# A change to a kernel

A Trainium2 kernel in Tile. Each change is traced through the code before it is run; then its result is given, and at the end why.

## The inputs

From the reference program:

~~~python
D_MODEL = 1024
BATCH = 1
SEQ = 512
DEPTH = 1
ML_HEADS = 4
ML_HEAD_DIM = 128
ML_WIDTH = ML_HEADS * ML_HEAD_DIM
ML_CHUNK = 128
CONV_WIDTH = 4
ATT_Q_HEADS = 8
ATT_KV_HEADS = 2
ATT_HEAD_DIM = 64
ATT_WIDTH = ATT_Q_HEADS * ATT_HEAD_DIM
ATT_KV_WIDTH = ATT_KV_HEADS * ATT_HEAD_DIM
WINDOW = 128
ROPE_THETA = 10000.0
D_MIX = ML_WIDTH + ATT_WIDTH
COL_SIZES = (2 * ML_WIDTH, ML_WIDTH, ML_WIDTH, ML_HEADS, ML_HEADS, ATT_WIDTH, ATT_KV_WIDTH, ATT_KV_WIDTH)
SPLIT_POINTS = tuple(sum(COL_SIZES[:i + 1]) for i in range(len(COL_SIZES) - 1))
D_IN_PROJ = sum(COL_SIZES)
N_GROUPS = 4
EXPERTS_PER_GROUP = 8
N_EXPERTS = N_GROUPS * EXPERTS_PER_GROUP
TOP_K_INNER = 2
D_EXPERT = 256
LN_EPS = 1e-5
ALPHA = (2.0 * DEPTH) ** 0.25
BETA = (8.0 * DEPTH) ** -0.25
kernel_name = "hymba_mlstm_swa_hiermoe_deepnorm"
~~~

The reference program's inputs, by name, type and shape:

~~~text
x: float32 [1, 512, 1024]
w_in: float32 [1, 1024, 2824]
conv_w: float32 [1, 4, 1024]
conv_b: float32 [1, 1024]
mlstm_gate_bias: float32 [1, 2, 4]
mlstm_norm_w: float32 [1, 512]
attn_sinks: float32 [1, 8]
w_out: float32 [1, 1024, 1024]
ln1_w: float32 [1, 1024]
ln1_b: float32 [1, 1024]
w_group_router: float32 [1, 1024, 4]
b_group_router: float32 [1, 4]
w_expert_router: float32 [1, 1024, 32]
b_expert_router: float32 [1, 32]
w_exp_gate: float32 [1, 32, 1024, 256]
w_exp_up: float32 [1, 32, 1024, 256]
w_exp_down: float32 [1, 32, 256, 1024]
ln2_w: float32 [1, 1024]
ln2_b: float32 [1, 1024]
~~~

## The kernel

This version passes the check below. Parts that the changes do not touch are left out, as marked.

~~~python
from itertools import chain
import numpy as np
import concourse.bass as bass
import concourse.tile as tile
from concourse import mybir
from concourse._compat import with_exitstack
from concourse.masks import make_identity
F32 = mybir.dt.float32
F32R = mybir.dt.float32r
BF16 = mybir.dt.bfloat16
F16 = mybir.dt.float16
I32 = mybir.dt.int32
U32 = mybir.dt.uint32
AF = mybir.ActivationFunctionType
OP = mybir.AluOpType
AX = mybir.AxisListType
ENG = mybir.EngineType
T = 512
DM = 1024
NCH = 4
P = 128
DIN = 2824
NE = 32
DE = 256
CAP = 64
NBLK = 48
ALPHA = 2.0 ** 0.25
EPS = 1e-5
BIG = 200000.0
SLOT = 1056
N0, NM, NR, NX = 12, 18, 10, 0
XPAIRS = 1
NV = 2
def ap_of(src, offset, dims):
    return bass.AP(tensor=src.tensor, offset=src.offset + offset, ap=dims)
@with_exitstack
def layer_kernel(ctx, tc, x, w_in, conv_w, conv_b, gate_bias, norm_w, sinks, w_out, ln1_w, ln1_b,
                 w_gr, b_gr, w_er, b_er, w_gate, w_up, w_down, ln2_w, ln2_b, cos_t, sin_t, out,
                 dbg=None):
    nc = tc.nc
    V, A, G, TE, SP = nc.vector, nc.scalar, nc.gpsimd, nc.tensor, nc.sync
    C = ctx.enter_context(tc.tile_pool(name="consts", bufs=1))
    W = ctx.enter_context(tc.tile_pool(name="small", bufs=2))
    PS = ctx.enter_context(tc.tile_pool(name="psum", bufs=1, space=bass.MemoryType.PSUM))
    DR = ctx.enter_context(tc.tile_pool(name="dram", bufs=1, space=bass.MemoryType.DRAM))
    ctx.enter_context(tc.manual_schedule(engines={ENG.SP}))
    pools = {}
    def open_pool(key, n, size, side):
        cm = tc.tile_pool(name=key, bufs=n, side=side, reuse_waits="tile")
        pools[key] = (cm, cm.__enter__(), size)
    def close_pool(key):
        pools.pop(key)[0].__exit__(None, None, None)
    def slot(name, dt=F32, pool="mix"):
        _, p_, n = pools[pool]
        return p_.tile([P, n], dt, tag="s", name=name)
    free = []
    def open_ring(key, n, side):
        open_pool(key, n, DM, side)
        free.extend([key] * n)
    def rslot(name):
        key = free.pop(0)
        return slot(name, pool=key)[:, :DM], key
    open_ring("ring0", N0, "left")
    open_pool("mix", NM, SLOT, "left")
    open_pool("wr", NR, SLOT, "left")
    open_pool("xt", 8, DM, "right")
    def bank(name, n=512, tag="m"):
        return PS.tile([P, n], F32, tag=tag, name=name, bufs={"m": 4, "t": 2, "pj": 2}[tag])
    def show(name, ap):
        if dbg is not None and name in dbg:
            SP.dma_start(dbg[name], ap)
    x2 = x.rearrange("b s d -> (b s) d")
    o2 = out.rearrange("b s d -> (b s) d")
    win = w_in[0]
    yd = DR.tile([2 * T, DM], F32, name="yd")
    COLS = [(2048, 264), (2312, 256), (2568, 256)] + [(256 * i, 256) for i in range(8)]
    raws = {}
    def load_w(i):
        c0, n = COLS[i]
        r = []
        for h in range(2):
            t = slot("wraw", pool="wr")[:, :4 * n].rearrange("p (j n) -> p j n", j=4)
            SP.dma_start(t, ap_of(win, h * 512 * DIN + c0, [[DIN, P], [P * DIN, 4], [1, n]]))
            r.append(t)
        raws[i] = r
    xc = []
    for c in range(NCH):
        t = slot("xc")[:, :DM]
        SP.dma_start(t, x2[c * P:(c + 1) * P])
        xc.append(t)
        if c == 0:
            load_w(0)
    ident = C.tile([P, P], F32, name="ident")
    make_identity(nc, ident)
    def bload(t, src, n):
        G.dma_start(t, ap_of(src, 0, [[0, P], [1, n]]))
        return t
    gbias = bload(C.tile([P, 8], F32, name="gbias"), gate_bias, 8)
    def par(*steps):
        steps = list(steps)
        while steps:
            for g in list(steps):
                if next(g, True):
                    steps.remove(g)
    def split(hi, lo, src, eng=V):
        A.activation(hi, src, AF.Copy)
        eng.tensor_tensor(lo, src, hi, op=OP.subtract)
    def mm3(o, lh, ll, rh, rl, start, stop):
        TE.matmul(o, lh, rh, start=start, stop=False)
        TE.matmul(o, ll, rh, start=False, stop=False)
        TE.matmul(o, lh, rl, start=False, stop=stop)
    def rsqrt(o, v, n):
        G.tensor_scalar(o, v, EPS, None, op0=OP.add)
        G.tensor_tensor(o, o, mhalf[:, 0:n], op=OP.pow)
    def ln_apply(xin, st, w, b, xo):
        mv = W.tile([P, 2], F32, name="lnmv")
        V.bn_aggr(mv, st)
        rs = W.tile([P, 1], F32, name="lnrs")
        rsqrt(rs, mv[:, 1:2], 1)
        for h in range(2):
            hs = slice(h * 512, (h + 1) * 512)
            V.scalar_tensor_tensor(xin[:, hs], xin[:, hs], mv[:, 0:1], w[:, hs], op0=OP.subtract,
                                   op1=OP.mult)
            V.scalar_tensor_tensor(xo[:, hs], xin[:, hs], rs, b[:, hs], op0=OP.mult, op1=OP.add)
    xh = [slot("xh", F32R, "xt").rearrange("p (j n) -> p j n", j=2) for _ in range(4)]
    xl = [slot("xl", F32R, "xt").rearrange("p (j n) -> p j n", j=2) for _ in range(4)]
    def x_t(c):
        for g in range(2):
            p_ = bank("xt", tag="t").rearrange("p (j n) -> p j n", j=4)
            for j in range(4):
                k = g * 4 + j
                TE.transpose(p_[:, j], xc[c][:, k * P:(k + 1) * P], ident)
            for h in range(2):
                q = g * 2 + h
                split(xh[q][:, :, c * P:(c + 1) * P], xl[q][:, :, c * P:(c + 1) * P],
                      p_[:, 2 * h:2 * h + 2])
    ws = {}
    def split_w(i):
        raw = raws.pop(i)
        n = COLS[i][1]
        r = []
        for h in range(2):
            hi = slot("wh", F32R, "wr")[:, :4 * n].rearrange("p (j n) -> p j n", j=4)
            lo = slot("wl", F32R, "wr")[:, :4 * n].rearrange("p (j n) -> p j n", j=4)
            split(hi, lo, raw[h])
            r.append((hi, lo))
        ws[i] = r
    def xs_mm(o, i, c):
        for j in range(8):
            hi, lo = ws[i][j // 4]
            cs = slice(c * P, (c + 1) * P)
            mm3(o, xh[j // 2][:, j % 2, cs], xl[j // 2][:, j % 2, cs], hi[:, j % 4], lo[:, j % 4],
                j == 0, j == 7)
    tq = {}
# ... lines 155 to 157 left out
    gates = C.tile([P, NCH, 8], F32, name="gates")
    def unit_att(i, c):
        n = COLS[i][1]
        off = [0, 264, 520][i]
        p_ = bank("pj", tag="pj")
        xs_mm(p_[:, :n], i, c)
        if i == 0:
            tq[c] = slot("tq")
            V.tensor_add(gates[:, c], p_[:, 0:8], gbias)
            A.copy(tq[c][:, 8:264], p_[:, 8:264])
        elif i == 1:
            A.copy(tq[c][:, off:off + n], p_[:, :n])
        else:
            A.copy(tq[c][:, off:648], p_[:, :648 - off])
            A.copy(av[:, c], p_[:, 648 - off:n])
    qk = [slot("qk")[:, :DM].rearrange("p (j n) -> p j n", j=2) for _ in range(4)]
    def qk_of(m):
        return qk[m // 2][:, m % 2]
    def unit_qk(m):
        i, half = 3 + m // 2, m % 2
        p_ = bank("pj", tag="pj")
        for j in range(8):
            hi, lo = ws[i][j // 4]
            a = hi[:, j % 4, half * P:(half + 1) * P]
            b = lo[:, j % 4, half * P:(half + 1) * P]
            mm3(p_, a, b, xh[j // 2][:, j % 2], xl[j // 2][:, j % 2], j == 0, j == 7)
        cv = slot("conv")
        acc, th = cv[:, 0:T], cv[:, T:2 * T]
        A.activation(acc, p_, AF.Identity, bias=cb[:, m:m + 1], scale=cw[:, 3, m:m + 1])
        for j in range(3):
            s = 3 - j
            V.scalar_tensor_tensor(acc[:, s:], p_[:, :T - s], cw[:, j, m:m + 1], acc[:, s:],
                                   op0=OP.mult, op1=OP.add)
        A.activation(th, acc, AF.Tanh, scale=0.5)
        V.scalar_tensor_tensor(qk_of(m), th, 1.0, acc, op0=OP.add, op1=OP.mult)
    va = [slot("va")[:, :2 * 516].rearrange("p (c h d) -> p c h d", c=2, h=4) for _ in range(2)]
    og = [slot("og")[:, :DM].rearrange("p (c n) -> p c n", c=2) for _ in range(2)]
    for t in va:
        V.memset(t[:, :, :, 128:129], 1.0)
    def unit_v(i, h):
        hf = i - 7
        p_ = bank("pj", tag="pj").rearrange("p (c n) -> p c n", c=2)
        for a in range(2):
            xs_mm(p_[:, a], i, 2 * h + a)
        A.copy(va[h][:, :, 2 * hf:2 * hf + 2, 0:128], p_.rearrange("p c (h d) -> p c h d", h=2))
    def unit_o(i, h):
        hf = i - 9
        hs = slice(hf * 256, (hf + 1) * 256)
        p_ = bank("pj", tag="pj").rearrange("p (c n) -> p c n", c=2)
        for a in range(2):
            xs_mm(p_[:, a], i, 2 * h + a)
        A.activation(og[h][:, :, hs], p_, AF.Tanh, scale=0.5)
        V.scalar_tensor_tensor(og[h][:, :, hs], og[h][:, :, hs], 1.0,
                               nw[:, None, hs].to_broadcast([P, 2, 256]), op0=OP.add, op1=OP.mult)
    kT = slot("kT")[:, :DM].rearrange("p (v n) -> p v n", v=2)
    attT = [slot("attT")[:, :DM].rearrange("p (c g n) -> p c g n", c=2, g=4) for _ in range(2)]
    rq, pr, den = {}, {}, {}
    def rope(c):
        s = slot("rope")
        rq[c] = s
        q4 = tq[c][:, 8:520].rearrange("p (h t d) -> p h t d", h=8, t=2)
        k4 = tq[c][:, 520:648].rearrange("p (h t d) -> p h t d", h=2, t=2)
        o4 = s[:, 0:512].rearrange("p (h t d) -> p h t d", h=8, t=2)
        rt = slot("rtmp")
        u4 = rt[:, 0:512].rearrange("p (h t d) -> p h t d", h=8, t=2)
        cs = cosd[:, c].rearrange("p (t d) -> p t d", t=2)
        sn = sind[:, c].rearrange("p (t d) -> p t d", t=2)
        G.tensor_mul(o4, q4, cs[:, None].to_broadcast([P, 8, 2, 32]))
        for t in range(2):
            G.tensor_mul(u4[:, :, t], q4[:, :, 1 - t], sn[:, None, t].to_broadcast([P, 8, 32]))
        G.tensor_add(o4, o4, u4)
        w4 = rt[:, 512:768].rearrange("p (a v t d) -> p a v t d", a=2, v=2, t=2)
        G.tensor_mul(w4[:, 0], k4, cs[:, None].to_broadcast([P, 2, 2, 32]))
        for t in range(2):
            G.tensor_mul(w4[:, 1, :, t], k4[:, :, 1 - t], sn[:, None, t].to_broadcast([P, 2, 32]))
        kr = s[:, 512:768].rearrange("p (v u d) -> p v u d", v=2, u=2)
        for u in range(2):
            G.tensor_add(kr[:, :, u], w4[:, 0].rearrange("p v t d -> p v (t d)"),
                         w4[:, 1].rearrange("p v t d -> p v (t d)"))
    def att_t(c):
        s = rq[c]
        p_ = bank("qt", tag="t").rearrange("p (j n) -> p j n", j=4)
        for j in range(4):
            TE.transpose(p_[:, j], s[:, j * P:(j + 1) * P], ident)
        A.copy(attT[c // 2][:, c % 2], p_)
        p2 = bank("kt", tag="t").rearrange("p (j n) -> p j n", j=4)
        for v in range(2):
            TE.transpose(p2[:, v], s[:, 512 + v * P:512 + (v + 1) * P], ident)
        A.copy(kT[:, :, c * P:(c + 1) * P], p2[:, 0:2])
    def att_s(c, v):
        if v == 0:
            pr[c] = slot("pr")[:, :DM].rearrange("p (h n) -> p h n", h=8)
            den[c] = W.tile([P, 5, 8], F32, name="den")
# ... lines 251 to 253 left out
        for a in range(2):
            for b in range(2):
                h = 4 * v + 2 * a + b
                rows = slice(64 * b, 64 * b + 64)
                o = pe[b][:, a] if c else pe[b][:, a, 1]
                TE.matmul(o, attT[c // 2][rows, c % 2, h // 2], kT[rows, v, k0:(c + 1) * P], start=True, stop=True)
        smv = sm.rearrange("p (a b) n -> p b a n", b=2)
        for b in range(2):
            if c:
                A.copy(smv[:, b], pe[b][:, :, 0])
            else:
                G.memset(smv[:, b], -1e30)
        for b in range(2):
# ... lines 267 to 282 left out
    def att_p(c, v):
        p_ = bank("pt", tag="t").rearrange("p (h n) -> p h n", h=4)
        for h in range(4):
            TE.transpose(p_[:, h], pr[c][:, 4 * v + h], ident)
        t = slot("pT")[:, :DM].rearrange("p (t h n) -> p t h n", t=2, h=4)
        pT[c, v] = t
        V.tensor_mul(t[:, 1], p_, triu[:, None].to_broadcast([P, 4, P]))
        if c:
            V.tensor_mul(t[:, 0], p_, kprev[:, None].to_broadcast([P, 4, P]))
    def att_o(c):
        p_ = bank("av")
        for t in ((0, 1) if c else (1,)):
            for v in range(2):
                TE.matmul(p_[64 * v:64 * v + 64], av[:, c - 1 + t, 64 * v:64 * v + 64],
                          pT[c, v][:, t].rearrange("p h n -> p (h n)"),
                          start=(t == 0 or c == 0), stop=(t == 1))
        A.copy(attT[c // 2][:, c % 2], p_.rearrange("p (g n) -> p g n", g=4))
    rows = slot("rows")
    lfp = rows[:, 768:896].rearrange("p (c h) -> p c h", c=NCH)
    ip = rows[:, 896:1024].rearrange("p (c h) -> p c h", c=NCH)
    V.memset(lfp, 0.0)
    V.memset(ip, 0.0)
    row = [rows[:, i * P:(i + 1) * P] for i in range(6)]
    mcol = C.tile([P, 4], F32, name="mcol")
    tok = C.tile([P, 4, NCH, 4], F32, name="tok")
    dec = C.tile([P, NCH, 4], F32, name="dec")
    V.memset(mcol, 0.0)
    def gates_lf():
        f = gates[:, :, 4:8]
        u = W.tile([P, NCH, 4], F32, name="glf")
        V.scalar_tensor_tensor(u, f, -1.0, f, op0=OP.mult, op1=OP.min)
        A.activation(u, u, AF.Exp)
        A.activation(u, u, AF.Ln, bias=1.0)
        V.scalar_tensor_tensor(lfp[:, :, 0:4], f, 0.0, u, op0=OP.min, op1=OP.subtract)
        V.tensor_copy(ip[:, :, 0:4], gates[:, :, 0:4])
    def gates_rows():
        l2 = lfp.rearrange("p c h -> p (c h)")
        p_ = bank("gr", tag="t")
# ... lines 321 to 334 left out
        V.tensor_tensor(ab, ab, cm, op=OP.add)
# ... lines 336 to 340 left out
    def gates_tok():
        p_ = bank("gt", tag="t").rearrange("p (q n) -> p q n", q=4)
        for q, r in enumerate((1, 3, 4, 5)):
            TE.transpose(p_[:, q], row[r], ident)
        V.tensor_copy(tok, p_.rearrange("p q (c h) -> p q c h", c=NCH)[:, :, :, 0:4])
        V.tensor_scalar(tok[:, 3], tok[:, 3], 0.25 * 128.0 ** -0.5, None, op0=OP.mult)
        p2 = bank("gd", tag="t")
        TE.matmul(p2[:, 0:P], mcol[:, 2:3].to_broadcast([P, P]), ident, start=True, stop=True)
        V.tensor_copy(dec, p2[:, 0:P].rearrange("p (c h) -> p c h", c=NCH)[:, :, 0:4])
    st = {}
    hml = {}
    def ml_w(c):
        p_ = bank("mw").rearrange("p (h n) -> p h n", h=4)
        TE.matmul(p_, identb, negm[:, None].to_broadcast([P, 4, P]), start=True, stop=False)
        for h in range(4):
            r = 32 * c + h
            TE.matmul(p_[:, h], ident[:, r:r + 1].to_broadcast([P, P]), row[2], start=False, stop=h == 3)
        st[c] = slot("st")[:, :DM].rearrange("p (t h n) -> p t h n", t=2, h=4)
        for h in range(4):
            A.activation(st[c][:, 0, h], p_[:, h], AF.Exp, bias=tok[:, 0, c, h:h + 1])
    def ml_s(c):
        p_ = bank("ms").rearrange("p (h n) -> p h n", h=4)
        cs = slice(c * P, (c + 1) * P)
# ... lines 364 to 373 left out
    def ml_n(c):
        cs = slice(c * P, (c + 1) * P)
# ... lines 376 to 380 left out
        sm = W.tile([P, 4, 4], F32, name="mls")
# ... lines 382 to 401 left out
        bs = W.tile([P, 4, 6], F32, name="mlb")
        mv = W.tile([P, 4, 2], F32, name="mlmv")
# ... lines 404 to 410 left out
    def ml_g(c):
        hc = hml[c // 2][:, c % 2].rearrange("p h d -> p (h d)")
        V.tensor_mul(hc, hc, og[c // 2][:, c % 2])
# ... lines 414 to 427 left out
    def part(e, i):
        src = (w_gate, w_up, w_down)[i // 2][0]
        a = src[e] if isinstance(e, int) else src[bass.ds(e, 1)].rearrange("o k n -> (o k) n")
        a = a.rearrange("(p j) n -> p j n", p=P)
        return a[:, i - 4] if i >= 4 else a[:, 4 * (i % 2):4 * (i % 2) + 4]
    def load_part(e, i):
        t, key = rslot("we")
        keys.append(key)
        if i < 4:
            t = t.rearrange("p (j n) -> p j n", j=4)
        SP.dma_start(t, part(e, i))
        return t
    keys = []
    def release(p, down):
        free.extend(keys[12 * p + 8:12 * p + 12] if down else keys[12 * p:12 * p + 8])
    loads = [(p, i, b) for p in range(16) for i in range(6) for b in range(2)]
    pairs = {p: ([], []) for p in range(16)}
    def prefetch(n):
        while loads and n > 0:
            p, i, b = loads.pop(0)
            pairs[p][b].append(load_part(2 * p + b, i))
            n -= 1
    def load_pair(es):
        r = ([], [])
        for i in range(6):
            for b in range(2):
                r[b].append(load_part(es[b], i))
        return r
    def need(i):
        if i not in raws:
            load_w(i)
        split_w(i)
# ... lines 460 to 467 left out
    identb = C.tile([P, P], BF16, name="identb")
    G.tensor_copy(identb, ident)
    onesb = C.tile([P, P], BF16, name="onesb")
    G.memset(onesb, 1.0)
    def tri(name, mult, op, dt=F32, val=1.0, fill=0.0):
        t = C.tile([P, P], F32, name=name) if dt == F32 else W.tile([P, P], F32, name="trif", bufs=1)
        G.memset(t, val)
        G.affine_select(t, t, pattern=[[mult, P]], compare_op=op, fill=fill, base=0,
                        channel_multiplier=-mult)
        if dt == F32:
            return t
        u = C.tile([P, P], dt, name=name)
        G.tensor_copy(u, t)
        return u
    sink = bload(C.tile([P, 8], F32, name="sink"), sinks, 8)
# ... lines 483 to 487 left out
    cw = C.tile([P, 4, 8], F32, name="cw")
    for j in range(4):
        G.dma_start(cw[:, j], ap_of(conv_w, j * DM, [[1, P], [P, 8]]))
    cb = C.tile([P, 8], F32, name="cb")
# ... lines 492 to 496 left out
    ntriu = C.tile([P, P], F32, name="ntriu")
    G.tensor_scalar(ntriu, triu, -1.0, None, op0=OP.mult)
    kprev = C.tile([P, P], F32, name="kprev")
# ... lines 500 to 502 left out
    rw = C.tile([P, 8, 36], F32, name="rw")
    G.dma_start(rw[:, :, 0:4], ap_of(w_gr, 0, [[4, P], [4 * P, 8], [1, 4]]))
    G.dma_start(rw[:, :, 4:36], ap_of(w_er, 0, [[32, P], [32 * P, 8], [1, 32]]))
    rb = C.tile([P, 36], F32, name="rb")
    G.dma_start(rb[:, 0:4], ap_of(b_gr, 0, [[0, P], [1, 4]]))
    G.dma_start(rb[:, 4:36], ap_of(b_er, 0, [[0, P], [1, 32]]))
    mhalf = C.tile([P, 4], F32, name="mhalf")
    G.memset(mhalf, -0.5)
    iot = C.tile([P, 2 * P], F32, name="iot")
    G.iota(iot, pattern=[[1, 2 * P]], base=0, channel_multiplier=0, allow_small_or_imprecise_dtypes=True)
    iot64 = C.tile([P, 7], F32, name="iot64")
    G.iota(iot64, pattern=[[64, 7]], base=64, channel_multiplier=0, allow_small_or_imprecise_dtypes=True)
    destc = C.tile([P, NCH, 2], F32, name="destc")
    G.iota(destc, pattern=[[P, NCH], [T, 2]], base=1, channel_multiplier=1,
           allow_small_or_imprecise_dtypes=True)
    zt = slot("zt")[:, :DM]
# ... lines 519 to 571 left out
    x1, x1h, x1l, amh, mlm, pys = [], [], [], {}, {}, {}
    def pair_of(d, c, name):
        if c // 2 not in d:
            d[c // 2] = [slot(name, F32R)[:, :DM].rearrange("p (c k n) -> p c k n", c=2, k=4)
                         for _ in range(2)]
        return [t[:, c % 2] for t in d[c // 2]]
    def att_split(c):
        hi, lo = pair_of(amh, c, "ams")
        split(hi, lo, attT[c // 2][:, c % 2])
    def ml_split(c):
        p_ = bank("mt", tag="t").rearrange("p (h n) -> p h n", h=4)
        for h in range(4):
            TE.transpose(p_[:, h], hml[c // 2][:, c % 2, h], ident)
        hi, lo = pair_of(mlm, c, "mls")
        split(hi, lo, p_)
    def out_mm(c, att, halves=(0, 1)):
        hi, lo = pair_of(amh if att else mlm, c, "")
        if att:
            pys[c] = [bank("py", tag="pj" if c == 2 else "m") for _ in range(2)]
        for h in halves:
            hs = slice(h * 512, (h + 1) * 512)
            for k in range(4):
                wh, wl = wos[4 * att + k]
                mm3(pys[c][h], hi[:, k], lo[:, k], wh[:, hs], wl[:, hs], bool(att) and k == 0,
                    not att and k == 3)
    def vec(name, src, t=None):
        t = slot(name)[:, :DM] if t is None else t
        SP.dma_start(t, ap_of(src, 0, [[0, P], [1, DM]]))
        return t
    ohs = C.tile([P, NCH, NE], BF16, name="ohs")
    rsc = slot("rsc")
    oh = rsc[:, 768:1024].rearrange("p (c k e) -> p c k e", c=NCH, k=2)
    rank = C.tile([P, NCH, 2], F32, name="rank")
    idf = C.tile([P, NCH, 2], F32, name="idf")
    cola = C.tile([P, NCH, 2], F32, name="cola")
    cwt = C.tile([P, NCH, 2], F32, name="cwt")
    gl8s = [C.tile([P, 8], F32, name=f"gl8{i}") for i in range(NCH)]
# ... lines 609 to 611 left out
    def norm_a(c, halves=(0, 1)):
        xc_ = x1[c]
        if c not in n1:
            n1[c] = (W.tile([P, 2, 6], F32, name="lnst"), W.tile([P, 4], F32, name="lnmv"))
        s6, mv = n1[c]
        for h in halves:
            hs = slice(h * 512, (h + 1) * 512)
            V.scalar_tensor_tensor(xc_[:, hs], xc_[:, hs], ALPHA, pys[c][h], op0=OP.mult, op1=OP.add)
            V.bn_stats(s6[:, h], xc_[:, hs])
        if 1 in halves:
            V.bn_aggr(mv[:, 0:2], s6)
            rsqrt(mv[:, 2:3], mv[:, 1:2], 1)
# ... lines 624 to 642 left out
    def x1_split(c):
        v = x1[c].rearrange("p (q j) -> p j q", j=8)
        x1h.append(slot("x1h", F32R)[:, :DM].rearrange("p (j q) -> p j q", j=8))
        x1l.append(slot("x1l", F32R)[:, :DM].rearrange("p (j q) -> p j q", j=8))
        split(x1h[c], x1l[c], v, G)
    xts = {}
    def route_t(c):
        xt = slot("x1T")[:, :DM].rearrange("p (j n) -> p j n", j=8)
        xts[c] = xt
        for g in range(2):
            p_ = bank("rt", tag="t").rearrange("p (j n) -> p j n", j=4)
            for j in range(4):
                k = 4 * g + j
                TE.transpose(p_[:, j], x1[c][:, k * P:(k + 1) * P], ident)
            A.copy(xt[:, 4 * g:4 * g + 4], p_)
    pls = {}
    def route_m(c):
        pls[c] = bank("lg")
        for j in range(8):
            TE.matmul(pls[c][:, 0:36], xts[c][:, j], rw[:, j], start=j == 0, stop=j == 7)
    rds = {}
    def route_d(c):
        lg = W.tile([P, 36], F32, name="lg", bufs=4)
# ... lines 666 to 670 left out
        gm = W.tile([P, 8], F32, name="gm", bufs=4)
        gi = W.tile([P, 8], U32, name="gi")
# ... lines 673 to 676 left out
        r = W.tile([P, 12], F32, name="rr", bufs=4)
        V.tensor_copy(r[:, 3:4], gi[:, 0:1])
        yield
        og_ = W.tile([P, 4], F32, name="ohg")
        V.tensor_scalar(og_, iot[:, 0:4], r[:, 3:4], -1e30, op0=OP.not_equal, op1=OP.mult)
        yield
        le = lg[:, 4:36].rearrange("p (g e) -> p g e", g=4)
        V.tensor_add(le, le, og_[:, :, None].to_broadcast([P, 4, 8]))
        yield
        ev = W.tile([P, 8], F32, name="ev", bufs=4)
        ix = W.tile([P, 8], U32, name="ix")
# ... lines 688 to 692 left out
        yield
        V.tensor_tensor(oh[:, c], iot[:, None, 0:NE].to_broadcast([P, 2, NE]),
                        idf[:, c, :, None].to_broadcast([P, 2, NE]), op=OP.is_equal)
        yield
        V.tensor_add(ohs[:, c], oh[:, c, 0], oh[:, c, 1])
        yield
        rds[c] = (r, gm, ev)
    def route_w(c):
        r, gm, ev = rds[c]
        V.tensor_scalar(r[:, 0:1], gm[:, 0:1], -1.0, None, op0=OP.mult)
        yield
        ex = W.tile([P, 4], F32, name="rex")
        A.activation(ex, gl8s[c][:, 0:4], AF.Exp, bias=r[:, 0:1], accum_out=r[:, 1:2])
        V.tensor_sub(r[:, 7:8], ev[:, 1:2], ev[:, 0:1])
        yield
        A.activation(r[:, 8:9], r[:, 7:8], AF.Exp)
        V.reciprocal(r[:, 2:3], r[:, 1:2])
        yield
        V.tensor_scalar(r[:, 9:10], r[:, 8:9], 1.0, None, op0=OP.add)
        yield
        V.reciprocal(r[:, 9:10], r[:, 9:10])
        yield
        V.tensor_mul(cwt[:, c, 0:1], r[:, 9:10], r[:, 2:3])
        yield
        V.tensor_mul(r[:, 10:11], r[:, 8:9], r[:, 9:10])
        yield
        V.tensor_mul(cwt[:, c, 1:2], r[:, 10:11], r[:, 2:3])
        yield
    def route_r(c):
# ... lines 722 to 725 left out
        t2 = W.tile([P, 2, NE], F32, name="rkt")
        V.tensor_mul(t2, oh[:, c], pk[:, None, 0:NE].to_broadcast([P, 2, NE]))
        yield
        V.tensor_reduce(rank[:, c], t2, axis=AX.X, op=OP.add)
        yield
        V.scalar_tensor_tensor(cola[:, c], idf[:, c], float(CAP), rank[:, c], op0=OP.mult, op1=OP.add)
        yield
        u = W.tile([P, 2], F32, name="over")
        V.tensor_scalar(u, rank[:, c], CAP - 0.5, BIG, op0=OP.is_gt, op1=OP.mult)
        yield
        V.tensor_add(cola[:, c], cola[:, c], u)
        yield
    def hot_tiles():
        return (slot("oh")[:, :DM].rearrange("p (c s) -> p c s", c=NCH),
                slot("ohr", F32R)[:, :DM].rearrange("p (c s) -> p c s", c=NCH))
    def hot(ts, c, col):
        V.tensor_scalar(ts[0][:, c], iot, col[:, 0:1], None, op0=OP.is_equal)
        yield
        V.scalar_tensor_tensor(ts[1][:, c], iot, col[:, 1:2], ts[0][:, c], op0=OP.is_equal, op1=OP.add)
        yield
    def pick(p_, j2, o, c, g, n=2):
        for s, w in enumerate((x1h, x1l)):
            TE.matmul(p_[:, j2, 0:P * n], w[c][:, 2 * g + j2], o[:, c, 0:P * n], start=c == 0 and s == 0 and j2 == 0,
                      stop=c == NCH - 1 and s == 1 and j2 == 1)
    def pick_out(xs, p_, g, n=2):
        d = xs[g // 2][:, 2 * (g % 2):2 * (g % 2) + 2, 0:P * n]
        if g % 2:
            V.tensor_copy(d, p_[:, :, 0:P * n])
        else:
            A.copy(d, p_[:, :, 0:P * n])
    def xs_tiles():
        return [slot("xs")[:, :DM].rearrange("p (j n) -> p j n", j=4) for _ in range(2)]
    def hots(p):
        ts, steps = hots_of(p)
        par(steps)
        return ts[1]
    def hots_of(p):
        ts = hot_tiles()
        def steps():
            t = W.tile([P, 8], F32, name="pcol")
            V.tensor_scalar(t, cola.rearrange("p c k -> p (c k)") if p < 16 else q[:, 6], -float(P * p),
                            None, op0=OP.add)
            yield
            for c in range(NCH):
                yield from hot(ts, c, t[:, 2 * c:2 * c + 2])
        return ts, steps()
    def pairs_x(o, n):
        xs = xs_tiles()
        for g in range(4):
            p_ = bank("xp", tag="t").rearrange("p (j n) -> p j n", j=2)
            for j in range(2):
                for c in range(NCH):
                    pick(p_, j, o, c, g, n)
            pick_out(xs, p_, g, n)
        return xs
    oh0 = None
    def first_hot(c):
        nonlocal oh0
        if c == 0:
            oh0 = hot_tiles()
        return hot(oh0, c, cola[:, c])
    xp0 = []
    def first_pick(c):
        if c == 0:
            xp0.extend(bank("xp", tag=t).rearrange("p (j n) -> p j n", j=2) for t in ("pj", "pj", "m", "m"))
        for g in range(4):
            for j in range(2):
                pick(xp0[g], j, oh0[1], c, g)
    NP = 16 + XPAIRS
    def pair_gu(xs, b, wa, wb):
        pg = bank("pg")
        for u in range(2):
            for j in range(8):
                for ab, w in enumerate((wa, wb)):
                    TE.matmul(pg[64 * ab:64 * ab + 64, 256 * u:256 * u + 256],
                              xs[j // 4][:, j % 4, P * b + 64 * ab:P * b + 64 * ab + 64], w[2 * u + j // 4][:, j % 4],
                              start=j == 0, stop=j == 7)
        return pg
    def pair_h(pg, h=None):
        h = slot("hid")[:, 0:DE] if h is None else h
        A.activation(h, pg[:, 0:256], AF.Silu)
        V.tensor_mul(h, h, pg[:, 256:512])
        return h
    def dn_mm(h, wt, ht=None):
        ph = bank("ph", tag="t")[:, 0:256].rearrange("p (j n) -> p j n", j=2)
        hv = h.rearrange("p (q j) -> p j q", j=2)
        for j in range(2):
            TE.transpose(ph[:, j], hv[:, j], ident)
        ht = (slot("ht")[:, 0:256] if ht is None else ht).rearrange("p (j n) -> p j n", j=2)
        V.tensor_copy(ht, ph)
        py = [bank("yo"), bank("yo")]
        for j in range(2):
            for ab in range(2):
                w = wt(ab, 4 + j)
                for u in range(2):
                    TE.matmul(py[u][64 * ab:64 * ab + 64], ht[:, j, 64 * ab:64 * ab + 64],
                              w[:, 512 * u:512 * u + 512], start=j == 0, stop=j == 1)
        return py
    def put(ys, si):
        G.indirect_dma_start(out=yd[:, :], out_offset=bass.IndirectOffsetOnAxis(ap=si, axis=0),
                             in_=ys, in_offset=None, bounds_check=2 * T - 1, oob_is_err=False)
    def scaled(py, cs, ys=None):
        ys = slot("ys")[:, :DM] if ys is None else ys
        A.activation(ys[:, 0:512], py[0], AF.Copy, scale=cs)
        V.tensor_scalar(ys[:, 512:1024], py[1], cs, None, op0=OP.mult)
        return ys
    def finish(py, si, cs, ys=None):
        put(scaled(py, cs, ys), si)
    def held(*w):
        return lambda ab, i: w[ab][i]
    def pair_dn(h, wa, wb, si, cs):
        finish(dn_mm(h, held(wa, wb)), si, cs)
    q = C.tile([P, 7, 8], F32, name="slq")
    rk8 = rank.rearrange("p c k -> p (c k)")
    id8 = idf.rearrange("p c k -> p (c k)")
    idxs = C.tile([P, NBLK // 2], I32, name="idxs")
    eid = C.tile([1, 16], I32, name="eid")
    more = C.tile([1, 2], I32, name="more")
    xcn = C.tile([NE, 10], F32, name="xcn")
    xi = C.tile([P, NE], F32, name="xi")
    xb = C.tile([P, NE], F32, name="xb")
    tv = C.tile([P, 2, NBLK // 2], F32, name="tv")
    cws = C.tile([P, NBLK // 2], F32, name="cws")
    tabs = []
    def slots_a():
        pn = bank("cnt")
        for c in range(NCH):
            TE.matmul(pn[0:NE, 0:1], ohs[:, c], onesb[:, 0:1], start=c == 0, stop=c == NCH - 1)
        V.tensor_copy(xcn[:, 8:9], pn[0:NE, 0:1])
        yield
        V.tensor_scalar(xcn[:, 0:7], iot64[0:NE], xcn[:, 8:9], None, op0=OP.is_lt)
        yield
        V.tensor_reduce(xcn[:, 9:10], xcn[:, 0:7], axis=AX.X, op=OP.add)
        yield
    def slots_b():
        ohr = slot("ohrk")[:, 0:512].rearrange("p (a e) -> p a e", a=8)
        ohb = slot("ohbk")[:, 0:768].rearrange("p (a t e) -> p a t e", a=8, t=2)
        c8 = cwt.rearrange("p c k -> p (c k)")
        tabs.extend((ohr, ohb))
        px = bank("xcum")
        xcb = xcn[:, 9:10].to_broadcast([NE, P])
        TE.matmul(px[:, 0:NE], xcb, triu[0:NE, 0:NE], start=True, stop=True)
        V.tensor_copy(xi, px[:, 0:NE])
        yield
        TE.matmul(px[:, 64:64 + NE], xcb, ident[0:NE, 0:NE], start=True, stop=True)
        V.tensor_sub(xb, xi, px[:, 64:64 + NE])
        yield
        o8 = oh.rearrange("p c k e -> p (c k) e")
        tmp = rsc[:, 0:256].rearrange("p (a e) -> p a e", a=8)
        V.tensor_mul(tmp, o8, xb[:, None].to_broadcast([P, 8, NE]))
        yield
        V.tensor_reduce(q[:, 0], tmp, axis=AX.X, op=OP.add)
        yield
        V.tensor_tensor(tmp[:, :, 0:7], rk8[:, :, None].to_broadcast([P, 8, 7]),
                        iot64[:, None].to_broadcast([P, 8, 7]), op=OP.is_ge)
        yield
        V.tensor_reduce(q[:, 1], tmp[:, :, 0:7], axis=AX.X, op=OP.add)
        yield
        V.scalar_tensor_tensor(q[:, 2], q[:, 1], -64.0, rk8, op0=OP.mult, op1=OP.add)
        yield
        V.scalar_tensor_tensor(q[:, 3], q[:, 1], 31.0, q[:, 0], op0=OP.add, op1=OP.add)
        yield
        V.tensor_sub(q[:, 3], q[:, 3], id8)
        yield
        V.tensor_scalar(q[:, 4], q[:, 1], 0.0, None, op0=OP.is_gt)
        yield
        V.tensor_mul(q[:, 3], q[:, 3], q[:, 4])
        yield
        V.tensor_add(q[:, 3], q[:, 3], id8)
        yield
        V.scalar_tensor_tensor(q[:, 6], q[:, 3], float(CAP), q[:, 2], op0=OP.mult, op1=OP.add)
        yield
        V.tensor_tensor(ohr, iot[:, None, 0:CAP].to_broadcast([P, 8, CAP]),
                        q[:, 2, :, None].to_broadcast([P, 8, CAP]), op=OP.is_equal)
        yield
        d8 = destc.rearrange("p c k -> p (c k)")
        for i in range(8):
            for t, w in enumerate((d8, c8)):
                V.tensor_scalar(ohb[:, i, t], iot[:, 0:NBLK], q[:, 3, i:i + 1], w[:, i:i + 1],
                                op0=OP.is_equal, op1=OP.mult)
                yield
    def slots_c():
        ohr, ohb = tabs
        pt = bank("slot")
        for i in range(8):
            TE.matmul(pt[0:CAP, 0:2 * NBLK], ohr[:, i], ohb[:, i].rearrange("p t e -> p (t e)"),
                      start=i == 0, stop=i == 7)
        pv = pt[0:CAP, 0:2 * NBLK].rearrange("p (t a b) -> p t b a", t=2, b=2)
        for h in range(2):
            V.tensor_copy(tv[64 * h:64 * h + 64, 0], pv[:, 0, h])
            V.tensor_copy(cws[64 * h:64 * h + 64], pv[:, 1, h])
        V.tensor_scalar(tv[:, 1], tv[:, 0], 0.0, BIG, op0=OP.is_equal, op1=OP.mult)
        V.scalar_tensor_tensor(tv[:, 1], tv[:, 0], -1.0, tv[:, 1], op0=OP.add, op1=OP.add)
        V.tensor_copy(idxs, tv[:, 1])
        ecm = rsc[0:1, 256:768].rearrange("p (a e) -> p a e", a=16)
        V.tensor_tensor(ecm, xi[0:1, None].to_broadcast([1, 16, NE]),
                        iot[0:1, 0:16, None].to_broadcast([1, 16, NE]), op=OP.is_le)
        ef = C.tile([1, 20], F32, name="ef")
        V.tensor_reduce(ef[:, 0:16], ecm, axis=AX.X, op=OP.add)
        V.tensor_scalar(eid, ef[:, 0:16], float(NE - 1), None, op0=OP.min)
        V.tensor_scalar(ef[:, 16:17], xi[0:1, NE - 1:NE], 0.5, 0.25, op0=OP.mult, op1=OP.add)
        V.tensor_copy(more[:, 0:1], ef[:, 16:17])
        V.tensor_scalar(more[:, 1:2], xi[0:1, NE - 1:NE], 2.0 * XPAIRS + 0.5, None, op0=OP.is_gt)
    close_pool("xt")
    open_pool("wo", 8, DM, "right")
    for kt in range(4, 8):
        load_wo(kt)
    for kt in range(4):
        load_wo(kt)
    for c in range(NCH):
        att_split(c)
        ml_g(c)
    for c in range(NCH):
        x1.append(slot("x1")[:, :DM])
        G.tensor_copy(x1[c][:, 0:1], attT[1][:, 1, 0, 0:1])
        SP.dma_start(x1[c], x2[c * P:(c + 1) * P])
    l1w, l1b = vec("l1w", ln1_w), vec("l1b", ln1_b)
    free.extend(["mix"] * NX)
    prefetch(NX)
    for h in range(2):
        show(f"att{h}", attT[h].rearrange("p c g n -> p (c g n)"))
        show(f"hml{h}", hml[h].rearrange("p c h d -> p (c h d)"))
    for c in range(3):
        out_mm(c, 1)
    ml_split(0)
    ml_split(1)
    out_mm(0, 0)
    ml_split(2)
    norm_a(0)
    par(norm_b(0))
    out_mm(1, 0)
    ml_split(3)
    out_mm(3, 1)
    norm_a(1)
    par(norm_b(1))
    close_pool("wr")
    open_ring("ring1", NR, "left")
    prefetch(NR)
    xs = xs_tiles()
    with tc.manual_schedule(engines={ENG.PE, ENG.DVE, ENG.Pool}):
# ... lines 966 to 969 left out
        norm_a(2)
        par(norm_b(2), route_d(0))
        route_t(1)
        out_mm(3, 0, (0,))
        x1_split(1)
        route_m(1)
        norm_a(3, (0,))
        par(route_d(1), chain(route_r(0), first_hot(0)))
        out_mm(3, 0, (1,))
        norm_a(3, (1,))
        route_t(2)
        route_m(2)
        par(norm_b(3))
        x1_split(2)
        first_pick(0)
        route_t(3)
        par(route_d(2), chain(route_r(1), first_hot(1)))
        route_m(3)
        x1_split(3)
        par(route_r(2))
        par(route_d(3), first_hot(2))
        first_pick(1)
        first_pick(2)
        par(route_r(3))
        par(first_hot(3))
        first_pick(3)
        for g in range(4):
            pick_out(xs, xp0[g], g)
        par(slots_a())
        pg = pair_gu(xs, 0, *pairs[0])
        hn, steps = hots_of(2)
        hn = hn[1]
        par(slots_b(), *[route_w(c) for c in range(NCH)], steps)
        hs01 = [pair_h(pg)]
        hs01.append(pair_h(pair_gu(xs, 1, *pairs[1])))
        slots_c()
    close_pool("wo")
    open_ring("ring2", 8, "right")
    prefetch(8)
    for n, t in (("idxs", idxs), ("eid", eid), ("cwt", cwt), ("idf", idf), ("rank", rank)):
        show(n, t)
    tok16 = C.tile([P, 4], F32, name="tok16")
    V.tensor_scalar(tok16[:, 0:1], tv[:, 0, 16:17], T + 0.5, -float(T), op0=OP.is_gt, op1=OP.mult)
    V.scalar_tensor_tensor(tok16[:, 0:1], tv[:, 0, 16:17], -1.0, tok16[:, 0:1], op0=OP.add, op1=OP.add)
    V.tensor_scalar(tok16[:, 1:2], tok16[:, 0:1], -2.0 * P, None, op0=OP.add)
    ys01 = [scaled(dn_mm(hs01[p], held(*pairs[p])), cws[:, p:p + 1]) for p in range(2)]
    xs = pairs_x(hn, 2)
    for d in range(2):
        for p in range(2):
            release(p, d > 0)
    prefetch(24)
    hn = hots(4)
    for p in range(2):
        put(ys01[p], idxs[:, p:p + 1])
    prev = None
    for p in range(2, 16):
# ... lines 1026 to 1028 left out
        if p + 2 < 16:
            while loads and free:
                prefetch(1)
        elif p == 14:
            pairs[16] = load_pair([SP.value_load(eid[0:1, k:k + 1], min_val=0, max_val=NE - 1)
                                   for k in range(2)])
        wa, wb = pairs.pop(p)
        h = pair_h(pair_gu(xs, p % 2, wa, wb))
        if p % 2:
            xs = pairs_x(hn, min(2, NP - p - 1))
            if p + 3 < NP:
                hn = hots(p + 3)
        if prev:
            pair_dn(*prev)
# ... lines 1043 to 1046 left out
    def tail_loads(after0=None):
        ya = []
        for c in range(NCH):
            ya.append([rslot("ya")[0] for _ in range(2)])
            for k in range(2):
                SP.dma_start(ya[c][k], yd[k * T + c * P:k * T + (c + 1) * P])
            if c == 0 and after0:
                after0()
        return ya
    def tail(ya):
        xa = []
        for c in range(NCH):
            z = rslot("xa")[0]
            xa.append(z)
            v = z.rearrange("p (q j) -> p j q", j=8)
            G.tensor_add(v, x1h[c].bitcast(F32), x1l[c].bitcast(F32))
            for h in range(2):
                hs = slice(h * 512, (h + 1) * 512)
                p_ = bank("zc")
                for s, t in enumerate((yh, yl)):
                    TE.matmul(p_, oh2[:, c * P:(c + 1) * P], t[:, hs], start=s == 0, stop=s == 1)
                V.scalar_tensor_tensor(z[:, hs], z[:, hs], ALPHA, p_, op0=OP.mult, op1=OP.add)
        for c in range(NCH):
            z = xa[c]
            s6 = W.tile([P, 2, 6], F32, name="lnst")
# ... lines 1072 to 1077 left out
            mv = W.tile([P, 4], F32, name="lnmv")
# ... lines 1079 to 1084 left out
                V.tensor_mul(z[:, hs], z[:, hs], l2[0][:, hs])
                G.tensor_add(z[:, hs], z[:, hs], l2[1][:, hs])
            SP.dma_start(o2[c * P:(c + 1) * P], z)
    l2 = []
    def load_l2():
        l2.extend(vec("l2", w, rslot("l2")[0]) for w in (ln2_w, ln2_b))
    ya = tail_loads(load_l2)
    wa, wb = pairs.pop(16)
    py = dn_mm(pair_h(pair_gu(xs, 0, wa, wb)), held(wa, wb))
    oh2 = slot("oh2", F32R)[:, 0:T]
    for i in range(2):
        V.tensor_scalar(oh2[:, 256 * i:256 * i + 256], iot, tok16[:, i:i + 1], None, op0=OP.is_equal)
    yh, yl = slot("yh", F32R)[:, :DM], slot("yl", F32R)[:, :DM]
    for u in range(2):
        us = slice(512 * u, 512 * u + 512)
        A.activation(yh[:, us], py[u], AF.Copy, scale=cws[:, 16:17])
        V.scalar_tensor_tensor(yl[:, us], py[u], cws[:, 16:17], yh[:, us], op0=OP.mult, op1=OP.subtract)
    tail(ya)
    dcol = C.tile([P, 8], F32, name="dcol")
    def dyn_pair(it):
        ig = W.tile([P, 1], I32, name="dig")
        V.tensor_copy(ig, idxs[:, bass.ds(it + 16, 1)])
        cs = W.tile([P, 1], F32, name="dcs")
        V.tensor_copy(cs, cws[:, bass.ds(it + 16, 1)])
        V.tensor_scalar(dcol, dcol, -float(P), None, op0=OP.add)
        es = [SP.value_load(eid[0:1, bass.ds(it * 2 + i, 1)], min_val=0, max_val=NE - 1)
              for i in range(2)]
        ts = hot_tiles()
        for c in range(NCH):
            par(hot(ts, c, dcol[:, 2 * c:2 * c + 2]))
        xd = pairs_x(ts[1], 1)
        wd = [ts[0].rearrange("p c s -> p (c s)"), slot("wd")[:, :DM]]
        def dload(ab, i):
            w = wd[ab]
            SP.dma_start(w.rearrange("p (j n) -> p j n", j=4) if i < 4 else w, part(es[ab], i))
            return w
        pg = bank("pg")
        for u in range(2):
            for g in range(2):
                for ab in range(2):
                    w = dload(ab, 2 * u + g).rearrange("p (j n) -> p j n", j=4)
                    for j in range(4):
                        TE.matmul(pg[64 * ab:64 * ab + 64, 256 * u:256 * u + 256],
                                  xd[g][:, j, 64 * ab:64 * ab + 64], w[:, j], start=g + j == 0,
                                  stop=g + j == 4)
        t = slot("hdyn")
        h = pair_h(pg, t[:, 0:DE])
        finish(dn_mm(h, dload, t[:, DE:2 * DE]), ig, cs, xd[0].rearrange("p j n -> p (j n)"))
    free.extend(["ring0"] * N0 + ["ring1"] * NR + ["ring2"] * 8)
    nmore = nc.values_load(more[0:1, 1:2], min_val=0, max_val=1)
    with tc.For_i(0, nmore, 1):
        V.tensor_scalar(dcol, q[:, 6], -float(P * (NP - 1)), None, op0=OP.add)
        nx = nc.values_load(more[0:1, 0:1], min_val=0, max_val=8)
        with tc.For_i(XPAIRS, nx, 1) as it:
            dyn_pair(it)
        tail(tail_loads())
    close_pool("ring2")
    close_pool("ring1")
    close_pool("mix")
    close_pool("ring0")
_INS = ["x", "w_in", "conv_w", "conv_b", "mlstm_gate_bias", "mlstm_norm_w", "attn_sinks", "w_out",
        "ln1_w", "ln1_b", "w_group_router", "b_group_router", "w_expert_router", "b_expert_router",
        "w_exp_gate", "w_exp_up", "w_exp_down", "ln2_w", "ln2_b"]
def rope_tables():
    half = 32
    inv = (np.float32(10000.0) ** (-np.arange(half, dtype=np.float32) / np.float32(half))).astype(np.float32)
    ang = np.arange(T, dtype=np.float32)[:, None] * inv[None, :]
    c, s = np.cos(ang).astype(np.float32), np.sin(ang).astype(np.float32)
    return (np.ascontiguousarray(np.concatenate([c, c], 1)),
            np.ascontiguousarray(np.concatenate([-s, s], 1)))
def kernel(**inputs):
# ... lines 1156 to 1161 left out
    for name, a in named:
        arrays[f"in_{name}"] = a
        args.append(nc.dram_tensor(f"in_{name}", a.shape, mybir.dt.from_np(a.dtype),
                                   kind="ExternalInput").ap())
    args.append(nc.dram_tensor("out_0", (1, T, DM), F32, kind="ExternalOutput").ap())
    with tile.TileContext(nc) as tc:
        layer_kernel(tc, *args)
    r = run_bass_kernel_spmd(nc, [arrays], core_ids=[0])
    return r.results[0]["out_0"]
~~~

## The check

Each version is built for the chip and then run in the instruction-level simulator with its race detector on. The run must end, and the outputs must be finite and agree with the reference within bounds. A version can fail by a data race, a semaphore race, a deadlock, NaN or inf, wrong values, a read of memory that it has not written, or a refusal by the build. The simulator fills memory that was never written with NaN and refuses most reads of bytes that still belong to an earlier tile. Tile gives a tile its slot at its first write; tiles of one tag take their slots in the order in which the code first writes them, while other ready work may be reordered; a deadlock over slots is found when the kernel is built. The race detector takes semaphore waits and drains, with what follows from them, as order. Queue order serves between TensorE's matmuls and transposes, except in the row-tile case below; on another engine it does not order a compute instruction's write after an earlier compute instruction's read, whatever the distance. It also counts as data races, when nothing orders them, two engines on one PSUM bank and 32-partition quadrant, reads included; two matmuls from different row tiles of one tiling mode into one bank and quadrant; and two Pool instructions in which different Q7 cores both read or both write the same 16 partitions, the cores being counted from each operand's start partition. A wait on an engine's compute instruction covers its earlier compute instructions. Most reads of SBUF or PSUM bytes last written under another tensor's name are refused, padding included.

## Change 1, to the kernel above

~~~diff
--- before.py
+++ after.py
@@ -28,7 +28,8 @@
 EPS = 1e-5
 BIG = 200000.0
 SLOT = 1056
-N0, NM, NR, NX = 12, 18, 10, 0
+N0, NM, NF, NR = 11, 13, 5, 10
+FRONT = {"xc", "rows", "kT", "zt", "conv", "og", "st", "x1", "rsc"}
 XPAIRS = 1
 NV = 2
 def ap_of(src, offset, dims):
@@ -50,8 +51,8 @@
         pools[key] = (cm, cm.__enter__(), size)
     def close_pool(key):
         pools.pop(key)[0].__exit__(None, None, None)
-    def slot(name, dt=F32, pool="mix"):
-        _, p_, n = pools[pool]
+    def slot(name, dt=F32, pool=None):
+        _, p_, n = pools[pool or ("front" if name in FRONT else "mix")]
         return p_.tile([P, n], dt, tag="s", name=name)
     free = []
     def open_ring(key, n, side):
@@ -63,6 +64,7 @@
     open_ring("ring0", N0, "left")
     open_pool("mix", NM, SLOT, "left")
     open_pool("wr", NR, SLOT, "left")
+    open_pool("front", NF, SLOT, "right")
     open_pool("xt", 8, DM, "right")
     def bank(name, n=512, tag="m"):
         return PS.tile([P, n], F32, tag=tag, name=name, bufs={"m": 4, "t": 2, "pj": 2}[tag])
@@ -170,11 +172,13 @@
         else:
             A.copy(tq[c][:, off:648], p_[:, :648 - off])
             A.copy(av[:, c], p_[:, 648 - off:n])
-    qk = [slot("qk")[:, :DM].rearrange("p (j n) -> p j n", j=2) for _ in range(4)]
+    qk = []
     def qk_of(m):
         return qk[m // 2][:, m % 2]
     def unit_qk(m):
         i, half = 3 + m // 2, m % 2
+        if not half:
+            qk.append(slot("qk")[:, :DM].rearrange("p (j n) -> p j n", j=2))
         p_ = bank("pj", tag="pj")
         for j in range(8):
             hi, lo = ws[i][j // 4]
@@ -190,18 +194,20 @@
                                    op0=OP.mult, op1=OP.add)
         A.activation(th, acc, AF.Tanh, scale=0.5)
         V.scalar_tensor_tensor(qk_of(m), th, 1.0, acc, op0=OP.add, op1=OP.mult)
-    va = [slot("va")[:, :2 * 516].rearrange("p (c h d) -> p c h d", c=2, h=4) for _ in range(2)]
-    og = [slot("og")[:, :DM].rearrange("p (c n) -> p c n", c=2) for _ in range(2)]
-    for t in va:
-        V.memset(t[:, :, :, 128:129], 1.0)
+    va, og = [], []
     def unit_v(i, h):
         hf = i - 7
+        if not hf:
+            va.append(slot("va")[:, :2 * 516].rearrange("p (c h d) -> p c h d", c=2, h=4))
+            V.memset(va[h][:, :, :, 128:129], 1.0)
         p_ = bank("pj", tag="pj").rearrange("p (c n) -> p c n", c=2)
         for a in range(2):
             xs_mm(p_[:, a], i, 2 * h + a)
         A.copy(va[h][:, :, 2 * hf:2 * hf + 2, 0:128], p_.rearrange("p c (h d) -> p c h d", h=2))
     def unit_o(i, h):
         hf = i - 9
+        if not hf:
+            og.append(slot("og")[:, :DM].rearrange("p (c n) -> p c n", c=2))
         hs = slice(hf * 256, (hf + 1) * 256)
         p_ = bank("pj", tag="pj").rearrange("p (c n) -> p c n", c=2)
         for a in range(2):
@@ -210,7 +216,7 @@
         V.scalar_tensor_tensor(og[h][:, :, hs], og[h][:, :, hs], 1.0,
                                nw[:, None, hs].to_broadcast([P, 2, 256]), op0=OP.add, op1=OP.mult)
     kT = slot("kT")[:, :DM].rearrange("p (v n) -> p v n", v=2)
-    attT = [slot("attT")[:, :DM].rearrange("p (c g n) -> p c g n", c=2, g=4) for _ in range(2)]
+    attT = []
     rq, pr, den = {}, {}, {}
     def rope(c):
         s = slot("rope")
@@ -236,6 +242,8 @@
                          w4[:, 1].rearrange("p v t d -> p v (t d)"))
     def att_t(c):
         s = rq[c]
+        if c % 2 == 0:
+            attT.append(slot("attT")[:, :DM].rearrange("p (c g n) -> p c g n", c=2, g=4))
         p_ = bank("qt", tag="t").rearrange("p (j n) -> p j n", j=4)
         for j in range(4):
             TE.transpose(p_[:, j], s[:, j * P:(j + 1) * P], ident)
@@ -736,12 +744,11 @@
         V.tensor_add(cola[:, c], cola[:, c], u)
         yield
     def hot_tiles():
-        return (slot("oh")[:, :DM].rearrange("p (c s) -> p c s", c=NCH),
-                slot("ohr", F32R)[:, :DM].rearrange("p (c s) -> p c s", c=NCH))
-    def hot(ts, c, col):
-        V.tensor_scalar(ts[0][:, c], iot, col[:, 0:1], None, op0=OP.is_equal)
-        yield
-        V.scalar_tensor_tensor(ts[1][:, c], iot, col[:, 1:2], ts[0][:, c], op0=OP.is_equal, op1=OP.add)
+        return slot("ohr", F32R)[:, :DM].rearrange("p (c s) -> p c s", c=NCH)
+    def hot(o, c, col):
+        V.tensor_scalar(o[:, c], iot, col[:, 0:1], None, op0=OP.is_equal)
+        yield
+        V.scalar_tensor_tensor(o[:, c], iot, col[:, 1:2], o[:, c].bitcast(F32), op0=OP.is_equal, op1=OP.add)
         yield
     def pick(p_, j2, o, c, g, n=2):
         for s, w in enumerate((x1h, x1l)):
@@ -756,9 +763,9 @@
     def xs_tiles():
         return [slot("xs")[:, :DM].rearrange("p (j n) -> p j n", j=4) for _ in range(2)]
     def hots(p):
-        ts, steps = hots_of(p)
+        o, steps = hots_of(p)
         par(steps)
-        return ts[1]
+        return o
     def hots_of(p):
         ts = hot_tiles()
         def steps():
@@ -790,7 +797,7 @@
             xp0.extend(bank("xp", tag=t).rearrange("p (j n) -> p j n", j=2) for t in ("pj", "pj", "m", "m"))
         for g in range(4):
             for j in range(2):
-                pick(xp0[g], j, oh0[1], c, g)
+                pick(xp0[g], j, oh0, c, g)
     NP = 16 + XPAIRS
     def pair_gu(xs, b, wa, wb):
         pg = bank("pg")
@@ -801,17 +808,17 @@
                               xs[j // 4][:, j % 4, P * b + 64 * ab:P * b + 64 * ab + 64], w[2 * u + j // 4][:, j % 4],
                               start=j == 0, stop=j == 7)
         return pg
-    def pair_h(pg, h=None):
-        h = slot("hid")[:, 0:DE] if h is None else h
+    def pair_h(pg):
+        h = W.tile([P, DE], F32, name="hid")
         A.activation(h, pg[:, 0:256], AF.Silu)
         V.tensor_mul(h, h, pg[:, 256:512])
         return h
-    def dn_mm(h, wt, ht=None):
+    def dn_mm(h, wt):
         ph = bank("ph", tag="t")[:, 0:256].rearrange("p (j n) -> p j n", j=2)
         hv = h.rearrange("p (q j) -> p j q", j=2)
         for j in range(2):
             TE.transpose(ph[:, j], hv[:, j], ident)
-        ht = (slot("ht")[:, 0:256] if ht is None else ht).rearrange("p (j n) -> p j n", j=2)
+        ht = W.tile([P, DE], F32, name="ht").rearrange("p (j n) -> p j n", j=2)
         V.tensor_copy(ht, ph)
         py = [bank("yo"), bank("yo")]
         for j in range(2):
@@ -940,8 +947,6 @@
         G.tensor_copy(x1[c][:, 0:1], attT[1][:, 1, 0, 0:1])
         SP.dma_start(x1[c], x2[c * P:(c + 1) * P])
     l1w, l1b = vec("l1w", ln1_w), vec("l1b", ln1_b)
-    free.extend(["mix"] * NX)
-    prefetch(NX)
     for h in range(2):
         show(f"att{h}", attT[h].rearrange("p c g n -> p (c g n)"))
         show(f"hml{h}", hml[h].rearrange("p c h d -> p (c h d)"))
@@ -998,14 +1003,14 @@
         par(slots_a())
         pg = pair_gu(xs, 0, *pairs[0])
         hn, steps = hots_of(2)
-        hn = hn[1]
         par(slots_b(), *[route_w(c) for c in range(NCH)], steps)
         hs01 = [pair_h(pg)]
         hs01.append(pair_h(pair_gu(xs, 1, *pairs[1])))
         slots_c()
     close_pool("wo")
-    open_ring("ring2", 8, "right")
-    prefetch(8)
+    close_pool("front")
+    open_ring("ring2", 8 + NF, "right")
+    prefetch(8 + NF)
     for n, t in (("idxs", idxs), ("eid", eid), ("cwt", cwt), ("idf", idf), ("rank", rank)):
         show(n, t)
     tok16 = C.tile([P, 4], F32, name="tok16")
@@ -1109,11 +1114,11 @@
         V.tensor_scalar(dcol, dcol, -float(P), None, op0=OP.add)
         es = [SP.value_load(eid[0:1, bass.ds(it * 2 + i, 1)], min_val=0, max_val=NE - 1)
               for i in range(2)]
-        ts = hot_tiles()
+        o = hot_tiles()
         for c in range(NCH):
-            par(hot(ts, c, dcol[:, 2 * c:2 * c + 2]))
-        xd = pairs_x(ts[1], 1)
-        wd = [ts[0].rearrange("p c s -> p (c s)"), slot("wd")[:, :DM]]
+            par(hot(o, c, dcol[:, 2 * c:2 * c + 2]))
+        xd = pairs_x(o, 1)
+        wd = [slot("wd")[:, :DM] for _ in range(2)]
         def dload(ab, i):
             w = wd[ab]
             SP.dma_start(w.rearrange("p (j n) -> p j n", j=4) if i < 4 else w, part(es[ab], i))
@@ -1127,10 +1132,8 @@
                         TE.matmul(pg[64 * ab:64 * ab + 64, 256 * u:256 * u + 256],
                                   xd[g][:, j, 64 * ab:64 * ab + 64], w[:, j], start=g + j == 0,
                                   stop=g + j == 4)
-        t = slot("hdyn")
-        h = pair_h(pg, t[:, 0:DE])
-        finish(dn_mm(h, dload, t[:, DE:2 * DE]), ig, cs, xd[0].rearrange("p j n -> p (j n)"))
-    free.extend(["ring0"] * N0 + ["ring1"] * NR + ["ring2"] * 8)
+        finish(dn_mm(pair_h(pg), dload), ig, cs, xd[0].rearrange("p j n -> p (j n)"))
+    free.extend(["ring0"] * N0 + ["ring1"] * NR + ["ring2"] * (8 + NF))
     nmore = nc.values_load(more[0:1, 1:2], min_val=0, max_val=1)
     with tc.For_i(0, nmore, 1):
         V.tensor_scalar(dcol, q[:, 6], -float(P * (NP - 1)), None, op0=OP.add)
~~~

### Trace

1. The hunks, in order.
- Constants: ring0 goes from 12 to 11 slots and mix from 18 to 13. `NF` = 5 is new, `NX` is removed, and `FRONT` names nine tiles.
- `slot`: names in `FRONT` go to pool "front", the rest to "mix"; the tag stays "s".
- `open_pool("front", NF, SLOT, "right")` comes before "xt".
- `qk` tiles are created inside `unit_qk` at even m.
- `va` and `og` tiles are created in `unit_v` and `unit_o`; the memset of column 128 moves into `unit_v`.
- `attT` tiles are created in `att_t` at even c.
- `hot_tiles` returns one F32R tile; `hot` writes it twice, in place, and reads it through `bitcast(F32)`.
- `hots`, `first_pick` and `hn` drop the index `[1]`.
- `pair_h` and `dn_mm` take "hid" and "ht" from W (bufs 2, [128, 256] fp32).
- `prefetch(NX)` is removed; NX was 0.
- "front" closes after "wo"; ring2 has 13 slots and prefetches 13.
- `dyn_pair`: one hot tile, two "wd" slots, no "hdyn"; `free` gets 13 ring2 keys.

2. SBUF space, per partition. A ring slot is 4096 B and a SLOT tile 4224 B. Before, first phase: 12×4096 + 18×4224 + 10×4224 + 8×4096 = 200192 B. After: 11×4096 + 13×4224 + 10×4224 + 5×4224 + 8×4096 = 196096 B. W grows by 2 tags × 2 bufs × 1024 B = 4096 B, which gives 200192 B again. Late phase before: 49152 + 76032 + 40960 + 32768 = 198912 B. After: 45056 + 54912 + 40960 + 53248 + 4096 = 198272 B. Neither phase grows. On the right side, front opens before xt, wo replaces xt, and wo closes before front, so the pools close in stack order.

3. Is front large enough at the start? The first front writes in code order are xc0 to xc3 by `SP.dma_start(t, x2[...])`, which is 4 slots. Next is `rows` by `V.memset(lfp, 0.0)`, the fifth slot. `zt`, `conv` and `kT` follow. The xc tiles are released after `x_t`, whose transposes read `xc[c]` and write only PSUM and the xt pool. They need no front slot, so the four slots come back. Where `x_t` and the `zt` write stand is in lines 460 to 467 and 519 to 571, which are left out.

4. Front in the middle phase. The long-lived tiles with printed readers are `rows` (read by `ml_w` through `row[2]`), `kT` (read by `att_s`), and `og` ×2, which live until `ml_g`; `zt` is used only in left-out lines. That is up to 4 slots besides `zt`, with `conv` ×8 and `st` ×4 passing through the rest. One free slot suffices if `st[c]` is released by `ml_n(c)` before `ml_w(c+1)` needs it, and `rows` and `kT` may be released earlier. The call order and the readers of `st` are left out, so no cycle can be shown from the printed lines.

5. Front in the routing phase. `x1` ×4 are first written by `G.tensor_copy(x1[c][:, 0:1], ...)`, after the loop of `ml_g(c)`, which holds the last printed read of `og`. `ml_g` takes no front slot, so by then both og slots return. `rsc` is first written in `route_d(0)` through `oh[:, c]`. The count is 4 + 1 = 5, exactly NF. The x1 tiles are last read in `route_t(3)` and `x1_split(3)`, and `rsc` in `slots_c` through `ecm`. All of these come before `close_pool("front")`. Later code uses `x1h`, `x1l`, `q`, `tv` and `cws`, which are mix or C tiles. `zt` is used only in omitted lines.

6. Mix with 13 slots, counted at the points that are visible.
- At `att_split`/`ml_split`: attT 2, hml 2, ams 4, l1w and l1b 2, mls 4 make 14 names in total. Both attT tiles are last read by `att_split` and the `G.tensor_copy` into x1, and neither waits on mls. The peak is therefore 12, and hml0 leaves after `ml_split(1)`.
- Manual block, from `out_mm(3, 1)` on: ams is released, leaving mls 4, l1 2, x1h0/x1l0, x1h1/x1l1, ohr and an x1T, which is 12. The mls pair 0 was finished at `out_mm(1, 0)`, so the real count is 10.
- At `pick_out`: x1h/x1l 8, oh0 1, xs 2 make 11. `pick_out` follows `first_pick(3)`, the last read of oh0.
- At `slots_b`: 8 + xs 2 + ohrk + ohbk + hn = 13. The five new or live tiles fit exactly, since hid no longer takes a mix slot and oh0 is released.
- After `slots_c`: 8 + ys 2 + hn + new xs 2 = 13. The old xs was last read by `pair_gu(xs, 1, ...)`. `hots(4)` needs a fourteenth slot, and it gets one when `pairs_x(hn, 2)` ends or when a `put` frees ys, neither of which waits on it.
- Loop, p = 3: 8 + hn + xs 2 + ys = 12, then the new hn after the picks. Fits.
- Final tail: 8 + oh2 + yh + yl = 11, plus xs until `pair_gu` ends, 13 at most.
- `dyn_pair`: 8 + o + xd 2 + wd 2 = 13.
The earlier phase (tq, rope, pr, pT, qk, va) depends on the omitted call order.

7. Does W "hid" with two buffers deadlock? `hs01` holds two hid tiles, both read by `dn_mm` before the third `pair_h` in code order. At p = 2, h2 is written and becomes `prev`. At p = 3, h3 is written and `pair_dn(*prev)` reads h2. At p = 4, h4 takes the slot of h2, whose transposes precede it in the code. Two live tiles at most. "ht" is read by matmuls in the same `dn_mm` call.

8. The ring budget. `free` totals 11 + 10 + 13 = 34 keys, against 30 before. Pairs 0 and 1 need 24 parts. Up to N0 + NR = 21 are loaded before the manual block, against 22 before. `loads` runs p, i, b, so pair 1's gate and up parts are loads 13 to 20, within 21, and `pair_gu(xs, 1, *pairs[1])` finds indices 0 to 3. The down parts, loads 21 to 24, are complete after `prefetch(13)`, before `dn_mm`. `prefetch(24)` follows 24 released keys.

9. The in-place `hot`. The first VectorE write sends 0/1 values into an F32R tile. The second reads the same elements as fp32 and writes them with the identical access pattern. The bytes were written under the same name "ohr", so the read is of written data. The Trainium skill, "VectorE: DVE Perf Modes", warns that a same-engine read after write needs a semaphore; both accesses are on one tile, so Tile draws that dependency. The sums 0, 1, 2 are exact. The final writer is F32R, as the matmul in `pick` consumes it. Whether a `tensor_scalar` with F32R output needs anything more, the Trainium skill does not say; the `oh2` line uses that form.

10. The moved `va` memset runs at `hf == 0` before both copies, so column 128 is written before any reader. Indexing `va[h]`, `og[h]` and `qk[m // 2]` needs ascending h and m in the omitted calls. In `dyn_pair`, each wd tile is written by `dload` before its matmuls, and rewrites are tracked on the tile.

11. No printed line yields a fault. The largest risk is a slot deadlock at build in front or mix during the omitted middle phase, since both pools are at their limit at the visible peaks. The riskiest new access is the in-place read `o[:, c].bitcast(F32)`, closed by the preceding `V.tensor_scalar(o[:, c], ...)` on the same tile. The forecast is a pass.

Verdict before the run: it passes the check (chance of passing: 50 in 100).

### Result

The version deadlocked.

~~~text
DeadlockException: Deadlock detected!
Tile ohr_5196 (needed by I-5161, BassTileLoopBlock from kernel.py::1141) is waiting for a slot of tag 's' of pool 'mix' (bufs=13); only 11 of that tag's slots are held (by oh2_4994, x1h_2496, x1h_2557, x1h_2648, x1h_2725, x1l_2497, x1l_2558, x1l_2649, x1l_2726, yh_4997, yl_4998), but this control-flow block can't start until as many are free as its body uses.
If the tiles on a line above must be live at the same time, raise bufs= for their tag or give some of them another tag.
  line 1170, in kernel: with tile.TileContext(nc) as tc:
~~~

## Trying a fix

Before the outer `tc.For_i(0, nmore, 1)`, mix holds 11 of 13 slots: `x1h` and `x1l` (8), `oh2`, `yh`, `yl`. The `tail` inside that loop reads all of them, so none can be released first. The body writes `ohr`, two `xs` and two `wd` in mix: 11 + 5 = 16. Before the change it was 11 + 6 = 17 of 18; the cut of `NM` to 13 set the fault off. Step 6 counted `dyn_pair` without `oh2`, `yh`, `yl`. Three tiles must leave mix. The weight rings are idle there, so `ohr` and `wd` fit in ring2 without more SBUF. The printed `free.extend` keeps old keys in front, so one ring could be named too often for the tail; the list needs an explicit spread.

~~~diff
--- before.py
+++ after.py
@@ -1115,9 +1115,9 @@
         es = [SP.value_load(eid[0:1, bass.ds(it * 2 + i, 1)], min_val=0, max_val=NE - 1)
               for i in range(2)]
-        o = hot_tiles()
+        o = slot("ohr", F32R, "ring2")[:, :DM].rearrange("p (c s) -> p c s", c=NCH)
         for c in range(NCH):
             par(hot(o, c, dcol[:, 2 * c:2 * c + 2]))
         xd = pairs_x(o, 1)
-        wd = [slot("wd")[:, :DM] for _ in range(2)]
+        wd = [slot("wd", pool="ring2")[:, :DM] for _ in range(2)]
         def dload(ab, i):
             w = wd[ab]
@@ -1134,5 +1134,5 @@
                                   stop=g + j == 4)
         finish(dn_mm(pair_h(pg), dload), ig, cs, xd[0].rearrange("p j n -> p (j n)"))
-    free.extend(["ring0"] * N0 + ["ring1"] * NR + ["ring2"] * (8 + NF))
+    free[:] = ["ring0"] * 8 + ["ring1"] * 8 + ["ring2"] * 8
     nmore = nc.values_load(more[0:1, 1:2], min_val=0, max_val=1)
     with tc.For_i(0, nmore, 1):
~~~

Mix then needs 11 + 2 `xs` = 13 of 13. The printed tail takes 12 ring keys, 8 from ring0 and 4 from ring1; ring2 gives 3 to `dyn_pair`. Even with both `l2` tiles in one ring, the needs stay at most 10 of 11, 6 of 10 and 5 of 13. Pool sizes stay as they are. The risk is a mix tile in the tail's left-out lines, or a data fault that the deadlock hid, such as in the in-place `hot`. Chance of passing: 80 in 100.

The patched version passed the check.

The run confirms that the deadlock is gone; the patched version was not run on a chip. The patch cures the fault for the check and keeps every pool size of the change. The `free[:]` line was not tested alone, so its need is unproven. "The weight rings are idle there" is false: the two `l2` tiles stay live in ring slots until the last `tail`, as the forecast's own count allows.

## Why change 1 failed

The deciding rule comes from the message: this control-flow block can't start until as many slots of the tag are free as its body takes. The block is the inner loop, `with tc.For_i(XPAIRS, nx, 1) as it:`, and the `tail` that would end the held tiles comes after it. In the original kernel, 18 − 11 = 7 slots were free for six body tiles, which protected these lines.

On a chip. The build stops while the instructions are being ordered, so no program exists and nothing reaches a chip.

The trace in hindsight. Step 6 went wrong in its line "`dyn_pair`: 8 + o + xd 2 + wd 2 = 13". It left out `oh2`, `yh` and `yl`, having counted them only under "Final tail". The printed code calls `tail` a second time, as `tail(tail_loads())` after the inner `For_i`, and `tail` reads `oh2` and `(yh, yl)` in its matmul. Even counting only the tiles live at once, with "ohr" released before the "wd" loads, there would be 11 + 4 = 15, against 13 slots. A search for the last reader of each mix tile would have shown this.

Step 11 is false in "No printed line yields a fault", and it placed the slot risk in the omitted middle phase. The byte sums of step 2 and the load indices of step 8 recount correctly.

To carry over. When a change shrinks a pool that a `For_i` body draws from, count as held every tile of that tag that is written before the loop and read in or after it, including through a helper called a second time. Then compare the free slots with the tiles the body takes.
